# A change to a kernel

A Trainium2 kernel in raw Bass for eight cores. Each change is traced through the code before it is run; then its result is given, and at the end why.

## The inputs

From the reference program:

~~~python
D_MODEL = 1024
BATCH = 8
SEQ = 2048
DEPTH = 1
GRID_W = 64
CTX_LEN = 256
LRU_WIDTH = 1024
LRU_HEADS = 8
LRU_HEAD_DIM = LRU_WIDTH // LRU_HEADS
LRU_C = 8.0
CONV_WIDTH = 4
CONV_PAD_LEFT = 2
CONV_PAD_RIGHT = CONV_WIDTH - 1 - CONV_PAD_LEFT
FOURIER_WIDTH = 512
FOURIER_GROUPS = 4
FOURIER_GROUP_DIM = FOURIER_WIDTH // FOURIER_GROUPS
N_BRANCHES = 2
IN_COLS = 2 * LRU_WIDTH + FOURIER_WIDTH + N_BRANCHES * D_MODEL
D_FF = 4 * D_MODEL
N_MOD = 6
EPS = 1e-6
POS_MAX_PERIOD = 10000.0
def setup_inputs(seed: int = 0) -> dict:
    key = jax.random.key(seed)
    ks = jax.random.split(key, 24)
    f32 = jnp.float32
    nrm = lambda k, shape, fan_in: jax.random.normal(k, shape, f32) * (fan_in ** -0.5)
    u = jax.random.uniform(ks[12], (DEPTH, 2, LRU_WIDTH), f32, minval=0.9, maxval=0.999)
    s = u ** (1.0 / LRU_C)
    lam = jnp.log(s) - jnp.log1p(-s)
    return {
        "x": jax.random.normal(ks[0], (BATCH, SEQ, D_MODEL), f32),
        "c": jax.random.normal(ks[1], (BATCH, D_MODEL), f32),
        "ctx": jax.random.normal(ks[2], (BATCH, CTX_LEN, D_MODEL), f32),
        "c_ctx": jax.random.normal(ks[3], (D_MODEL,), f32),
        "w_mod": nrm(ks[4], (DEPTH, D_MODEL, N_MOD * D_MODEL), D_MODEL),
        "b_mod": 0.01 * jax.random.normal(ks[5], (DEPTH, N_MOD * D_MODEL), f32),
        "g_mix": 1.0 + 0.05 * jax.random.normal(ks[6], (DEPTH, D_MODEL), f32),
        "w_in": nrm(ks[7], (DEPTH, D_MODEL, IN_COLS), D_MODEL),
        "conv_w": nrm(ks[8], (DEPTH, CONV_WIDTH, LRU_WIDTH), CONV_WIDTH),
        "conv_b": 0.01 * jax.random.normal(ks[9], (DEPTH, LRU_WIDTH), f32),
        "w_a": nrm(ks[10], (DEPTH, 2, LRU_HEADS, LRU_HEAD_DIM, LRU_HEAD_DIM), LRU_HEAD_DIM),
        "b_a": 0.01 * jax.random.normal(ks[11], (DEPTH, 2, LRU_WIDTH), f32),
        "w_x": nrm(ks[13], (DEPTH, 2, LRU_HEADS, LRU_HEAD_DIM, LRU_HEAD_DIM), LRU_HEAD_DIM),
        "b_x": 0.01 * jax.random.normal(ks[14], (DEPTH, 2, LRU_WIDTH), f32),
        "lam": lam,
        "w_lru_out": nrm(ks[15], (DEPTH, LRU_WIDTH, D_MODEL), LRU_WIDTH),
        "w_f_out": nrm(ks[16], (DEPTH, FOURIER_WIDTH, D_MODEL), FOURIER_WIDTH),
        "w_out": nrm(ks[17], (DEPTH, D_MODEL, D_MODEL), D_MODEL),
        "g_mlp": 1.0 + 0.05 * jax.random.normal(ks[18], (DEPTH, D_MODEL), f32),
        "w1": nrm(ks[19], (DEPTH, D_MODEL, D_FF), D_MODEL),
        "w2": nrm(ks[20], (DEPTH, D_FF, D_MODEL), D_FF),
        "g_final": 1.0 + 0.05 * jax.random.normal(ks[21], (D_MODEL,), f32),
    }
~~~

## The kernel

This version passes the check below. Parts that the changes do not touch are left out, as marked.

~~~python
import math
import numpy as np
import ml_dtypes
from contextlib import ExitStack
import concourse.bass as bass
import concourse.mybir as mybir
from concourse.bass_utils import run_bass_kernel_spmd
F32 = mybir.dt.float32
BF16 = mybir.dt.bfloat16
AF = mybir.ActivationFunctionType
ALU = mybir.AluOpType
T = 2048
D = 1024
CT = 256
TL = CT + T
XL = TL + CT
EPS = 1e-6
NV = 176
GMOD1, GMOD1C, GMOD2, HGT1 = 0, 8, 16, 24
HBA, HBX, HCS, NQ, QQ, EPSC = 32, 48, 64, 80, 81, 82
V_C, V_CC, V_BM, V_GMIX, V_GMLP, V_CW, V_CB, V_BA, V_BX, V_LAM, V_GF = 0, 8, 16, 64, 72, 80, 112, 120, 136, 152, 168
XOFF = [0] + [CT + b * 512 for b in range(4)]
BLEN = [CT, 512, 512, 512, 512]
DOFF = [XOFF, [T] + [b * 512 for b in range(4)]]
BO = (2, 3, 0, 1)
SUMS = (0, 4, 8, 10, 12, 16)
# ... lines 27 to 35 stand in the diff
W1B = (0, 1, 4, 5)
W2B = (2, 3, 6)
FORD = tuple(range(8)) + tuple(range(16, 32)) + tuple(range(8, 16))
KB = 1024
def build_program():
    nc = bass.Bass("TRN2", target_bir_lowering=False)
    def din(name, shape, dt=F32):
        return nc.dram_tensor(name, shape, dt, kind="ExternalInput").ap()
    x_d = din("x", [4, 128, 8, 512])
    ctx_d = din("ctx", [128, 8, CT])
    pos_d = din("pos", [128, 384])
    vecs_d = din("vecs", [128, NV])
    wma_d = din("wma", [4, 128, 8, 512])
    wmb_d = din("wmb", [16, 128, 2, 8, 128])
    win_d = din("win", [20, 128, 8, 128])
    wg1_d = din("wg1", [4, 128, 2, 8, 128])
    wg2_d = din("wg2", [8, 128, 8, 128])
    wg_d = din("wg", [8, 128, 4, 128])
    wlru_d = din("wlru", [4, 128, 2, 8, 128])
    wfo_d = din("wfo", [8, 128, 4, 128])
    wout_d = din("wout", [2, 128, 4, 8, 128])
    w1_d = din("w1", [8, 128, 4, 8, 128])
    w2_d = din("w2", [8, 128, 32, 128])
    fc_d = din("fc", [128, 256], BF16)
    ct_d = din("ctab", [2, 128, 4, 512], BF16)
    st_d = din("stab", [2, 128, 4, 512], BF16)
    alt_d = din("alt", [128, 2], BF16)
    midrow_d = din("midrow", [1, 512], BF16)
    identf_d = din("identf", [128, 128], F32)
    out_d = nc.dram_tensor("out", [4, 128, 8, 512], F32, kind="ExternalOutput").ap()
    x1_d = nc.dram_tensor("x1_scr", [4, 128, 8, 512], F32, kind="Internal").ap()
    banks = [nc.alloc_psum_tensor("bank%d" % i, [128, 512], F32) for i in range(8)]
# ... lines 68 to 84 left out
    vecs = keep("vecs", [128, NV], F32)
# ... lines 86 to 138 left out
    for d in range(2):
        thr.append(at("thr%d" % d, [128, TL], F32, o))
        aa.append(at("aa%d" % d, [128, TL], F32, o + 4 * TL))
        o += 8 * TL
    mult = [at("mult%d" % d, [128, TL], BF16, o + d * 2 * TL) for d in range(2)]
    o += 4 * TL
    thi = [at("thi%d" % d, [128, TL], BF16, o + d * 2 * TL) for d in range(2)]
    o += 4 * TL
    xc1 = at("xc1", [128, XL], BF16, o)
    o += 2 * XL
    xc = [xc0, xc1]
# ... lines 150 to 208 left out
    pe_u, a_mir, v_fold, v_quad, v_umid = sem("pe_u"), sem("a_mir"), sem("v_fold"), sem("v_quad"), sem("v_umid")
    pe_z, a_z, v_z, pe_zm, a_zm = sem("pe_z"), sem("a_z"), sem("v_z"), sem("pe_zm"), sem("a_zm")
    pe_p, pe_q, pe_ny, a_p, a_ny, v_yf = sem("pe_p"), sem("pe_q"), sem("pe_ny"), sem("a_p"), sem("a_ny"), sem("v_yf")
    pe_f, v_f, p_dg = sem("pe_f"), sem("v_f"), sem("p_dg")
    pe_g, a_g, a_exp, a_sqg, a_mult = (
        sem("pe_g"), sem("a_g"), sem("a_exp"), sem("a_sqg"), sem("a_mult"))
    v_t1, v_bt, v_h, v_hs, v_yl = sem("v_t1"), sem("v_bt"), sem("v_h"), sem("v_hs"), sem("v_yl")
    pe_g2, a_g2, pe_fo, v_t2 = sem("pe_g2"), sem("a_g2"), sem("pe_fo"), sem("v_t2")
    pe_uy, a_uy, pe_mm, v_mm = sem("pe_uy"), sem("a_uy"), sem("pe_mm"), sem("v_mm")
    v_hv2 = sem("v_hv2")
    pe_g1, a_g1, pe_l, v_tm, v_mg = sem("pe_g1"), sem("a_g1"), sem("pe_l"), sem("v_tm"), sem("v_mg")
    p_xp, pe_o, v_x1, a_sq2, v_acc2 = sem("p_xp"), sem("pe_o"), sem("v_x1"), sem("a_sq2"), sem("v_acc2")
    pe_s2, a_rt2, a_rs2, v_xn2, a_h2 = sem("pe_s2"), sem("a_rt2"), sem("a_rs2"), sem("v_xn2"), sem("a_h2")
    pe_1, a_1, v_1 = sem("pe_1"), sem("a_1"), sem("v_1")
    pe_2, v_2, a_sq3, v_acc3 = sem("pe_2"), sem("v_2"), sem("a_sq3"), sem("v_acc3")
    pe_s3, a_rt3, a_rs3, v_fin = sem("pe_s3"), sem("a_rt3"), sem("a_rs3"), sem("v_fin")
    ring, place = [], {}
    def piece(kind, i, s, n):
        place[kind, i] = len(ring)
        ring.append((s, n))
    def piece4(kind, i, bs=range(4)):
        s = {"fo": v_t2, "g2": a_g2, "uy": a_uy}[kind]
        for b in bs:
            piece(kind, 4 * i + b, s, 4 * i + b + 1)
    def mods_before(h, j):
        return sum(sum(m) for m in MODS[:h]) + sum(MODS[h][:j])
    def piece_mod(h, j):
        if MODS[h][j]:
            piece("mod", mods_before(h, j), v_mm, mods_before(h, j) + 1)
    piece4("g2", 0)
    piece4("fo", 0)
# ... lines 240 to 248 stand in the diff
        piece_mod(h, 1)
        if h != 5:
            piece4("fo", h)
        piece_mod(h, 2)
        if h == 6:
            piece4("g2", 7, range(2))
    assert mods_before(7, 2) == 16
    def g1_at(b, dc):
        return 8 * (dc // 4) + 4 * b + dc % 4 if b < 2 else 8 * b + dc
    def g1_bank(i):
        return banks[G1B[i % 6] if i < 16 else 4 + i % 2]
    def yv(h):
        return yt[:, :, h, :]
    def sp_prog(e):
        e.dma_start(out=vecs[:], in_=vecs_d).then_inc(d_vec, 16)
        e.dma_start(out=pos[:], in_=pos_d).then_inc(d_pos, 16)
        e.dma_start(out=identf[:], in_=identf_d).then_inc(d_id, 16)
        def load_x(n):
            for i in range(2):
                e.dma_start(out=xb[n][:, 4 * i:4 * i + 4, :], in_=x_d[BO[n]][:, 4 * i:4 * i + 4, :]).then_inc(d_x[n][i], 16)
        load_x(0)
        load_x(1)
        e.wait_ge(d_wf[1], 16)
        load_x(2)
        load_x(3)
        e.dma_start(out=xcb[:], in_=ctx_d).then_inc(d_ctx, 16)
        e.dma_start(out=fcm[:], in_=fc_d).then_inc(d_four, 16)
        e.dma_start(out=alt[:], in_=alt_d).then_inc(d_four, 16)
        e.dma_start(out=midrow[:], in_=midrow_d).then_inc(d_four, 16)
        e.wait_ge(a_h, AH1[3])
# ... lines 279 to 327 left out
    def pe_prog(e):
        def norm_sum(n, parts):
# ... lines 330 to 333 left out
            for q in parts:
                if 2 <= n < 4:
                    e.wait_ge(v_red, 2 * (n - 2) + q // 2 + 1)
                elif n == 4:
# ... lines 338 to 343 left out
        def in_four(n):
            for g in range(4):
# ... lines 346 to 349 left out
                elif n < 3:
                    e.wait_ge(a_mir, 4 * (n - 1) + g + 1)
                else:
                    e.wait_ge(v_fold, 2 * (g + 1))
                for k in range(8):
                    if g == 0 and n == 0:
                        e.wait_ge(v_hm, k + 1)
                    elif g == 0 and n >= 2 and k >= 6:
                        e.wait_ge(v_hm, 2 * n + k - 1)
                    elif g == 0:
# ... lines 360 to 366 left out
        def in_x(h, b):
# ... lines 368 to 370 left out
            if i >= 2:
                e.wait_ge(v_f, i - 1)
# ... lines 373 to 378 left out
            ins.then_inc(pe_f, 1)
        def conv(h, b):
# ... lines 381 to 384 left out
            e.wait_ge(v_f, max(10 * h + 5, i - 1))
            n = BLEN[b]
# ... lines 387 to 389 left out
            ins.then_inc(pe_f, 1)
        def chan_dft(n):
            g, j = n // 4, n % 4
            e.wait_ge(v_quad, 4 * (g + 1))
            if n >= 2:
                e.wait_ge(a_z if j % 2 == 0 else v_z, n // 2)
            bank = banks[6 + j % 2]
            for i in range(2):
                ts = slice((2 * j + i) * 128, (2 * j + i + 1) * 128)
                e.matmul(bank[:, i * 256:i * 256 + 128], lhsT=ue[g][:, ts], rhs=fcm[:, 0:128], start=True, stop=True)
                ins = e.matmul(bank[:, i * 256 + 128:i * 256 + 256], lhsT=uo[g][:, ts], rhs=fcm[:, 128:256],
                               start=True, stop=True)
            ins.then_inc(pe_z, 1)
        def seq_dft(n):
            g, par = n // 2, n % 2
            e.wait_ge(a_p, n) if n > 0 else e.wait_ge(a_z, 8)
            if n == 0:
                e.wait_ge(v_z, 8)
                e.wait_ge(d_tab[0], 16)
                e.wait_ge(d_tab[1], 16)
            for i in range(4):
                ins = e.matmul(banks[6][:], lhsT=Z[:, 4 * par + i, g, 0:128], rhs=ctab[:, par, i, :], start=i == 0,
                               stop=par == 1 and i == 3)
            if par == 0:
                e.wait_ge(a_zm, 1)
                ins = e.matmul(banks[6][:], lhsT=zmid[0:1, g * 128:(g + 1) * 128], rhs=midrow[0:1, :], start=False, stop=True)
            ins.then_inc(pe_p, 1)
            if n > 0:
                e.wait_ge(v_yf, 2 * n)
            for i in range(4):
                ins = e.matmul(banks[7][:], lhsT=Z[:, 4 * par + i, g, 128:256], rhs=stab[:, par, i, :], start=i == 0,
                               stop=i == 3)
            ins.then_inc(pe_q, 1)
        def seq_middle():
            e.wait_ge(a_p, 8)
            for g in range(4):
                for i in range(4):
                    e.matmul(banks[6][:, g:g + 1], lhsT=Z[:, i, g, 0:128], rhs=alt[:, 0:1], start=i == 0, stop=False)
                ins = e.matmul(banks[6][:, g:g + 1], lhsT=zmid[0:1, g * 128:(g + 1) * 128], rhs=midrow[0:1, 0:1],
                               start=False, stop=True)
            ins.then_inc(pe_ny, 1)
        def gates(h, d, b):
            p = 10 * h + 5 * d + b
            n = BLEN[b]
            if d == 0:
                e.wait_ge(v_f, 10 * h + 5 + b + 1)
                if b == 0:
                    e.wait_ge(d_wgt, 16 * (h + 1))
            for q in range(2):
                if p >= 2:
                    e.wait_ge(a_g, 2 * (p - 2) + q + 1)
                e.matmul(banks[2 * (p % 2) + q][:, 0:n], lhsT=wgt[:, 2 * q + d, :], rhs=xc[h % 2][:, XOFF[b]:XOFF[b] + n],
# ... lines 442 to 448 left out
        def gate2(dc, b):
            if b == 0:
                e.wait_ge(d_wg2, 16 * (dc + 1))
            bank = bank_for("g2", 4 * dc + b)
            for k in range(8):
                ins = e.matmul(bank[:], lhsT=wg2[:, k, :], rhs=hT[:, b, k, :], start=k == 0, stop=k == 7)
            ins.then_inc(pe_g2, 1)
        def four_out(dc, b):
            if b == 0:
                e.wait_ge(d_wfo, 16 * (dc + 1))
            bank = bank_for("fo", 4 * dc + b)
            for k in range(4):
                ins = e.matmul(bank[:], lhsT=wfo[:, k, :], rhs=yfT[:, k, b * 512:(b + 1) * 512], start=k == 0, stop=k == 3)
            ins.then_inc(pe_fo, 1)
        def in_y(h, b):
# ... lines 464 to 468 left out
            bank = bank_for("uy", 4 * h + b)
            for k in range(8):
                ins = e.matmul(bank[:], lhsT=w[:, k, :], rhs=hT[:, b, k, :], start=k == 0, stop=k == 7)
            ins.then_inc(pe_uy, 1)
        def mod_rest(h, j):
            if MODS[h][j] == 0:
                return
            i = mods_before(h, j)
            e.wait_ge(d_wmb, 16 * (i + 1))
            bank = bank_for("mod", i)
            for c in range(2):
                for k in range(8):
                    ins = e.matmul(bank[:, c:c + 1], lhsT=wmb[:, c, k, :], rhs=siluc[:, k:k + 1], start=k == 0, stop=k == 7)
            ins.then_inc(pe_mm, 1)
        def gate1(b, dcs):
            for dc in dcs:
                i = g1_at(b, dc)
                if b == 0 and dc % 2 == 0:
                    e.wait_ge(d_wg1[dc // 2], 16)
                if i >= 16:
                    e.wait_ge(a_g1, i - 1)
                elif i >= 6:
                    e.wait_ge(a_g1, i - 5)
                elif i == 2:
                    e.wait_ge(a_g, 160)
                elif i == 0:
                    e.wait_ge(v_f, 80)
                for k in range(8):
                    ins = e.matmul(g1_bank(i)[:], lhsT=wg1[dc // 4][:, dc % 4, k, :], rhs=hT[:, b, k, :], start=k == 0,
                                   stop=k == 7)
                ins.then_inc(pe_g1, 1)
# ... lines 500 to 534 left out
        def up(b, f):
# ... lines 536 to 541 left out
            elif i == 0:
# ... lines 543 to 549 left out
        def down(p, j):
# ... lines 551 to 556 left out
            elif i == 0:
# ... lines 558 to 565 left out
        def sum3(p):
            cs = PART[p]
            if p == 0:
                e.wait_ge(a_rt2, 4)
            else:
                e.wait_ge(a_rt3, p)
            e.wait_ge(v_acc3, 7 * (p + 1))
            e.matmul(banks[7][:, 0:cs.stop - cs.start], lhsT=ones[:], rhs=acc3[:, cs], start=True, stop=True).then_inc(pe_s3, 1)
        e.wait_ge(v_ones, 1)
        norm_sum(0, range(4))
        norm_sum(1, range(4))
        e.wait_ge(a_pre, 1)
        for b in range(4):
            e.wait_ge(d_wma[b], 16)
            for j in range(4):
                for k in range(8):
                    ins = e.matmul(banks[b][:, 2 * j:2 * j + 2], lhsT=wma[b][:, k, j * 128:(j + 1) * 128],
                                   rhs=siluc[:, k:16:8], start=k == 0, stop=k == 7)
            ins.then_inc(pe_mod, 1)
        in_four(0)
        in_x(0, 0)
        in_four(1)
        norm_sum(2, (2,))
        in_x(0, 1)
        in_four(2)
        in_x(0, 2)
        norm_sum(4, range(4))
        in_four(3)
        in_x(0, 3)
        in_x(0, 4)
        e.wait_ge(d_four, 48)
# ... lines 597 to 604 stand in the diff
                if h == 0:
                    in_x(1, b)
                    for n in ZX[b]:
                        chan_dft(n)
                elif b < 4:
                    in_y(h - 1, b)
            mod_rest(h, 0)
            if h == 0:
                e.wait_ge(v_umid, 4)
                e.wait_ge(v_z, 8)
                for q in range(4):
                    ins = e.matmul(banks[7][0:1, q * 128:(q + 1) * 128], lhsT=umid[:, q:q + 1], rhs=fcm[:, 0:128],
                                   start=True, stop=True)
                ins.then_inc(pe_zm, 1)
                for b in range(5):
                    conv(1, b)
                    if b % 2 == 1:
                        seq_dft(b // 2)
            elif h < 6:
                for b in range(5):
                    conv(h + 1, b)
            elif h == 6:
                for b in range(4):
                    four_out(5, b)
            for b in range(5):
                gates(h, 1, b)
                if b < 4:
                    if h == 0:
                        seq_dft(2 + b)
                    elif h < 7:
                        gate2(h, b)
                    else:
                        in_y(7, b)
            mod_rest(h, 1)
# ... lines 639 to 655 stand in the diff
                gate2(7, 3)
                gate1(0, (2, 3))
            if h != 5:
                for b in range(4):
                    four_out(h, b)
            mod_rest(h, 2)
            if h == 6:
                gate2(7, 0)
                gate2(7, 1)
        gate1(1, range(4))
        gate1(0, range(4, 8))
        gate1(1, range(4, 8))
        lru_out(0)
# ... lines 669 to 677 stand in the diff
        for b in range(4):
            for f in range(32):
                up(b, f)
                if f == 3:
                    if b == 0:
                        sum2(3)
                    else:
                        sum3(b - 1)
            for j in range(8):
                down(b, j)
        for j in range(8):
            down(4, j)
            if j == 1:
                sum3(3)
        sum3(4)
    def act_prog(e):
        def squares(n, q):
            src = xcb if n == 4 else xb[n]
            w = CT if n == 4 else 512
            if n == 4:
                e.wait_ge(d_ctx, 16)
            else:
                e.wait_ge(v_add, 2 * n + q // 2 + 1)
            if n == 4 and q >= 2:
                e.wait_ge(p_tree, q - 1)
            elif 4 * n + q >= 2:
                e.wait_ge(v_tree, 4 * n + q - 1)
            e.activation(out=sq[q % 2][:, :, 0:w], in_=src[:, 2 * q:2 * q + 2, :], func=AF.Square).then_inc(a_sq, 1)
        def root(n):
            w = CT if n == 4 else 512
            e.wait_ge(pe_sum, SUMS[n + 1])
            if n >= 2:
                e.wait_ge(v_xn, 5 * (n - 1))
            e.activation(out=rs[n % 2][:, 0:w], in_=banks[6 + n % 2][:, 0:w], func=AF.Ln, scale=1.0 / D,
                         bias=hv[:, EPSC:EPSC + 1]).then_inc(a_rt, 1)
            e.wait_ge(a_rt, n + 1)
            e.activation(out=rs[n % 2][:, 0:w], in_=rs[n % 2][:, 0:w], func=AF.Exp, scale=-0.5).then_inc(a_rs, 1)
        def modulate(n, ks):
            if n == 1:
                e.wait_ge(v_hv, 2)
            for k in ks:
                e.wait_ge(v_xn, 5 * n + XNK[k] + 1)
                if n == 4:
                    e.activation(out=hcT[:, k, :], in_=xcb[:, k, :], func=AF.Identity,
                                 scale=hv[:, GMOD1C + k:GMOD1C + k + 1], bias=modC[:, k:k + 1]).then_inc(a_h, 1)
                else:
                    e.activation(out=hT[:, BO[n], k, :], in_=xb[n][:, k, :], func=AF.Identity,
                                 scale=hv[:, GMOD1 + k:GMOD1 + k + 1], bias=modL[:, k:k + 1]).then_inc(a_h, 1)
        def mirror(n, g):
            i = 4 * n + g
            e.wait_ge(pe_u, i + 1)
            if n == 0:
                e.activation(out=mir[g][:, 1024:1025], in_=banks[i % 4][:, 0:1], func=AF.Identity)
            e.activation(out=mir[g][:, n * 512:(n + 1) * 512], in_=banks[i % 4][:], func=AF.Identity).then_inc(a_mir, 1)
        def x_out(b):
            e.wait_ge(pe_f, b + 1)
            if b == 0:
# ... lines 735 to 740 stand in the diff
            e.activation(out=Z[:, 2 * j:2 * j + 2, g, :], in_=banks[6][:].rearrange("p (a b) -> p a b", a=2),
                         func=AF.Identity).then_inc(a_z, 1)
        def gates(h, d, b):
            col = d * 8 + h
            if h > 0 and b == 0:
                e.wait_ge(v_bt, 2 * (h - 1) + d + 1)
            n = BLEN[b]
            do = DOFF[d][b]
            p = 10 * h + 5 * d + b
            e.wait_ge(pe_g, 2 * p + 1)
            e.activation(out=thr[d][:, do:do + n], in_=banks[2 * (p % 2)][:, 0:n], func=AF.Tanh, scale=0.5,
                         bias=hv[:, HBA + col:HBA + col + 1]).then_inc(a_g, 1)
            e.wait_ge(pe_g, 2 * p + 2)
            e.activation(out=thi[d][:, do:do + n], in_=banks[2 * (p % 2) + 1][:, 0:n], func=AF.Tanh, scale=0.5,
                         bias=hv[:, HBX + col:HBX + col + 1]).then_inc(a_g, 1)
        def decay(h, d):
            col = d * 8 + h
            if h > 0:
                e.wait_ge(v_h, 2 * (h - 1) + d + 1)
            e.wait_ge(a_g, 20 * h + 10 * d + 10)
            e.activation(out=aa[d][:], in_=thr[d][:], func=AF.Exp, scale=hv[:, HCS + col:HCS + col + 1],
                         bias=hv[:, HCS + col:HCS + col + 1]).then_inc(a_exp, 1)
        def square(h, d):
            e.wait_ge(a_exp, 2 * h + d + 1)
            e.activation(out=thr[d][:], in_=aa[d][:], func=AF.Square).then_inc(a_sqg, 1)
        def root_gate(h, d):
            e.wait_ge(a_sqg, 2 * h + d + 1)
            if h > 0:
                if d == 0:
                    e.wait_ge(v_hs, h)
                else:
                    e.wait_ge(v_yl, h)
            e.activation(out=mult[d][:], in_=thr[d][:], func=AF.Sqrt, scale=hv[:, NQ:NQ + 1],
                         bias=hv[:, QQ:QQ + 1]).then_inc(a_mult, 1)
        def gate2(dc, b):
            i = 4 * dc + b
            if dc > 0:
                e.wait_ge(v_t2, i - 3)
            e.wait_ge(pe_g2, i + 1)
            e.activation(out=g2b[:, b, :], in_=banks[6 + place["g2", i] % 2][:], func=AF.Tanh, scale=0.5).then_inc(a_g2, 1)
# ... lines 781 to 785 left out
        def gate1(b, dcs):
            for dc in dcs:
                i = g1_at(b, dc)
                if b >= 2:
                    e.wait_ge(v_tm, 8 * (b - 2) + dc + 1)
                elif b == 1 and dc == 0:
                    e.wait_ge(a_mult, 16)
                e.wait_ge(pe_g1, i + 1)
                e.activation(out=g1[b % 2][:, G1S[dc], :], in_=g1_bank(i)[:], func=AF.Tanh, scale=0.5).then_inc(a_g1, 1)
# ... lines 795 to 806 left out
        def norm2(b):
# ... lines 808 to 810 left out
            e.activation(out=rs2[:], in_=banks[6 + b % 2][:], func=AF.Ln, scale=1.0 / D,
                         bias=hv[:, EPSC:EPSC + 1]).then_inc(a_rt2, 1)
# ... lines 813 to 815 left out
        def modulate2(b, k):
            e.wait_ge(v_xn2, 8 * b + k + 1)
            e.activation(out=hT[:, b, k, :], in_=xn2[k % 2][:], func=AF.Identity, scale=hv[:, GMOD2 + k:GMOD2 + k + 1],
                         bias=modL[:, 24 + k:25 + k]).then_inc(a_h2, 1)
# ... lines 820 to 838 left out
        def root3(p):
            cs = PART[p]
            e.wait_ge(pe_s3, p + 1)
            e.activation(out=sq3[:, cs], in_=banks[7][:, 0:cs.stop - cs.start], func=AF.Ln, scale=1.0 / D,
                         bias=hv[:, EPSC:EPSC + 1]).then_inc(a_rt3, 1)
# ... lines 844 to 846 left out
        e.activation(out=siluc[:], in_=vecs[:, 0:16], func=AF.Silu).then_inc(a_pre, 1)
        e.activation(out=hv[:, HCS:HCS + 16], in_=vecs[:, V_LAM:V_LAM + 16], func=AF.Exp, scale=-1.0).then_inc(a_pre, 1)
        e.wait_ge(a_pre, 2)
        e.activation(out=hv[:, HCS:HCS + 16], in_=hv[:, HCS:HCS + 16], func=AF.Ln, bias=1.0).then_inc(a_pre, 1)
        e.wait_ge(v_pre, 1)
        for q in range(4):
            squares(0, q)
        root(0)
        for q in range(4):
            squares(1, q)
        root(1)
        modulate(1, range(8))
        for g in range(4):
            mirror(0, g)
        squares(2, 0)
        squares(2, 1)
        x_out(0)
        squares(2, 2)
        squares(2, 3)
        for g in range(4):
            mirror(1, g)
        root(2)
        squares(3, 0)
        squares(3, 1)
        modulate(2, range(6))
        squares(3, 2)
        squares(3, 3)
        x_out(1)
        for q in range(4):
            squares(4, q)
        root(3)
        modulate(3, range(6))
        root(4)
        x_out(2)
# ... lines 881 to 888 stand in the diff
            e.wait_ge(pe_p, n + 1)
            e.activation(out=psb[n % 2][:], in_=banks[6][:], func=AF.Identity).then_inc(a_p, 1)
        for h in range(8):
            for b in range(5):
# ... lines 893 to 900 stand in the diff
            if h < 7:
                decay(h, 0)
                if h == 0:
                    p_out(0)
                square(h, 0)
            if h == 0:
                p_out(1)
            for b in range(5):
                gates(h, 1, b)
                if b < 4 and h == 0:
                    p_out(2 + b)
                elif b < 4 and h < 7:
                    gate2(h, b)
                elif b < 4:
                    gelu(7, b)
            if h == 7:
                decay(7, 0)
                gate1(0, (0, 1))
                square(7, 0)
            decay(h, 1)
            if h == 0:
                p_out(6)
            if h == 7:
                gate2(7, 2)
                gate2(7, 3)
            square(h, 1)
            if h == 0:
                p_out(7)
                e.wait_ge(pe_ny, 1)
                e.activation(out=yfT[:, :, 1024:1025], in_=banks[6][:, 0:4].rearrange("p (a b) -> p a b", b=1),
                             func=AF.Identity).then_inc(a_ny, 1)
            if h == 7:
                gate1(0, (2, 3))
            root_gate(h, 0)
            root_gate(h, 1)
            if h == 6:
                gate2(7, 0)
                gate2(7, 1)
            if h == 0:
                e.wait_ge(v_yf, 16)
                for b in range(4):
                    gate2(0, b)
        gate1(1, range(4))
        gate1(0, range(4, 8))
        gate1(1, range(4, 8))
        gate1(2, range(8))
        for b in range(3):
            squares2(b)
            norm2(b)
            for k in range(8):
                modulate2(b, k)
# ... lines 952 to 958 stand in the diff
                relu(b, f)
                if b == 0 and f == 5:
                    norm2(3)
                if b == 0 and 6 <= f < 14:
                    modulate2(3, f - 6)
                if b > 0 and f == 5:
                    root3(b - 1)
            for j in range(8):
                square3(b, j)
        for j in range(8):
            square3(4, j)
            if j == 1:
                root3(3)
        root3(4)
    def rev(t):
        return bass.AP(t, TL - 1, [[TL, 128], [-1, TL]])
    def vec_prog(e):
        def add_pos(n, i):
            b = BO[n]
            e.wait_ge(d_pos, 16)
            e.wait_ge(d_x[n][i], 16)
            rows = bass.AP(pos, 8 * b, [[384, 128], [32, 4], [1, 8], [0, 64]])
            cols = bass.AP(pos, 128, [[384, 128], [64, 4], [0, 8], [1, 64]])
            v = xb[n][:, 4 * i:4 * i + 4, :].rearrange("p k (r c) -> p k r c", r=8)
            e.tensor_tensor(out=v, in0=v, in1=rows if i == 0 else cols, op=ALU.add).then_inc(v_add, 1)
        def tree(n, q):
            e.wait_ge(a_sq, 4 * n + q + 1)
            if n > 0 and q == 0:
                e.wait_ge(pe_sum, SUMS[n])
            e.tensor_tensor(out=red[q][:], in0=sq[q % 2][:, 0, :], in1=sq[q % 2][:, 1, :],
# ... lines 989 to 1012 left out
        def fold(n, g):
            b = BO[n]
            i = 4 * n + g
            bank = banks[i % 4]
# ... lines 1017 to 1021 left out
            first, mirrored = bank[:, 0:1], m[:, at0:at0 + 1]
# ... lines 1023 to 1029 left out
            e.tensor_tensor(out=(eh if b else el)[g][:], in0=bank[:], in1=back, op=ALU.add).then_inc(v_fold, 1)
            e.tensor_tensor(out=(oh if b else ol)[g][:], in0=bank[:], in1=back, op=ALU.subtract).then_inc(v_fold, 1)
        def quad(g):
            e.wait_ge(v_fold, 8 + 2 * (g + 1))
            cos_high = bass.AP(eh[g], 511, [[512, 128], [-1, 511]])
            sin_high = bass.AP(oh[g], 511, [[512, 128], [-1, 511]])
            e.tensor_tensor(out=ue[g][:, 1:512], in0=el[g][:, 1:512], in1=cos_high, op=ALU.add).then_inc(v_quad, 1)
            e.tensor_tensor(out=ue[g][:, 513:1024], in0=el[g][:, 1:512], in1=cos_high, op=ALU.subtract).then_inc(v_quad, 1)
            e.tensor_tensor(out=uo[g][:, 1:512], in0=ol[g][:, 1:512], in1=sin_high, op=ALU.subtract).then_inc(v_quad, 1)
            e.tensor_tensor(out=uo[g][:, 513:1024], in0=ol[g][:, 1:512], in1=sin_high, op=ALU.add).then_inc(v_quad, 1)
        def x_out(h, b):
            i = 10 * h + b
            e.wait_ge(pe_f, i + 1)
            dst = uxcp[:, 2:2 + CT] if b == 4 else uxp[:, 2 + BO[b] * 512:2 + (BO[b] + 1) * 512]
            e.tensor_copy(out=dst, in_=banks[4 + i % 2][:, 0:CT if b == 4 else 512]).then_inc(v_f, 1)
        def conv_out(h, b):
            i = 10 * h + 5 + b
            n = BLEN[b]
            cb = vecs[:, V_CB + h:V_CB + h + 1]
            bank = banks[4 + i % 2]
            e.wait_ge(pe_f, i + 1)
            ins = e.tensor_scalar(out=xc[h % 2][:, XOFF[b]:XOFF[b] + n], in0=bank[:, 0:n], scalar1=cb, scalar2=None,
                                  op0=ALU.add)
            if b == 0:
                ins = e.tensor_scalar(out=xc[h % 2][:, TL:TL + n], in0=bank[:, 0:n], scalar1=cb, scalar2=None, op0=ALU.add)
            ins.then_inc(v_f, 1)
        def z_out(n):
            g, j = n // 4, n % 4
            e.wait_ge(pe_z, n + 1)
            e.tensor_copy(out=Z[:, 2 * j:2 * j + 2, g, :],
                          in_=banks[7][:].rearrange("p (a b) -> p a b", a=2)).then_inc(v_z, 1)
        def y_four(n):
# ... lines 1062 to 1066 left out
            e.tensor_tensor(out=yfT[:, g, par:1024:2], in0=psb[n % 2][:], in1=banks[7][:], op=ALU.add).then_inc(v_yf, 1)
            j0 = 1 - par
            back = bass.AP(yfT, g * T + T - par - 2 * j0, [[4 * T, 128], [-2, 512 - j0]])
            e.tensor_tensor(out=back, in0=psb[n % 2][:, j0:512], in1=banks[7][:, j0:512], op=ALU.subtract).then_inc(v_yf, 1)
        def gate_x(h, d):
            e.wait_ge(a_g, 20 * h + 10 * d + 10)
            e.wait_ge(v_f, 10 * h + 10)
            e.scalar_tensor_tensor(out=thi[d][:], in0=thi[d][:], scalar=1.0,
                                   in1=xc[h % 2][:, 0:TL] if d == 0 else xc[h % 2][:, CT:XL],
# ... lines 1076 to 1090 left out
        def both(h):
            e.wait_ge(v_h, 2 * h + 2)
            e.tensor_tensor(out=mult[1][:, 0:T], in0=mult[0][:, CT:TL], in1=mult[1][:, 0:T], op=ALU.add).then_inc(v_hs, 1)
# ... lines 1094 to 1104 left out
        def mod_rest(h, j):
            if MODS[h][j] == 0:
                return
            i = mods_before(h, j)
            c0 = 16 + 2 * i
            e.wait_ge(pe_mm, i + 1)
            e.tensor_tensor(out=modL[:, c0:c0 + 2], in0=banks[6 + place["mod", i] % 2][:, 0:2],
                            in1=vecs[:, V_BM + c0:V_BM + c0 + 2], op=ALU.add).then_inc(v_mm, 1)
# ... lines 1113 to 1172 left out
        def final(p, js):
            cs = PART[p]
            e.wait_ge(a_rs3, p + 1)
            for j in js:
                xx = x2a[min(p, 3)] if j < 4 else x2b
                e.scalar_tensor_tensor(out=xx[:, j % 4, cs], in0=xx[:, j % 4, cs], scalar=vecs[:, V_GF + j:V_GF + j + 1],
# ... lines 1179 to 1184 left out
        e.tensor_scalar(out=hv[:, HBA:HBA + 16], in0=vecs[:, V_BA:V_BA + 16], scalar1=0.5, scalar2=None, op0=ALU.mult)
        e.tensor_scalar(out=hv[:, HBX:HBX + 16], in0=vecs[:, V_BX:V_BX + 16], scalar1=0.5, scalar2=None, op0=ALU.mult)
# ... lines 1187 to 1193 left out
        normalise(0)
        reduce(1)
        normalise(1)
        for b in range(4):
            vb = V_BM + 4 * b
            e.wait_ge(pe_mod, b + 1)
            e.tensor_tensor(out=modL[:, 4 * b:4 * b + 4], in0=banks[b][:, 0:8:2], in1=vecs[:, vb:vb + 4], op=ALU.add)
            e.tensor_tensor(out=modC[:, 4 * b:4 * b + 4], in0=banks[b][:, 1:8:2], in1=vecs[:, vb:vb + 4],
                            op=ALU.add).then_inc(v_mod, 1)
        e.wait_ge(v_mod, 4)
        e.scalar_tensor_tensor(out=hv[:, GMOD1:GMOD1 + 8], in0=modL[:, 8:16], scalar=1.0, in1=vecs[:, V_GMIX:V_GMIX + 8],
                               op0=ALU.add, op1=ALU.mult).then_inc(v_hv, 1)
        e.scalar_tensor_tensor(out=hv[:, GMOD1C:GMOD1C + 8], in0=modC[:, 8:16], scalar=1.0,
                               in1=vecs[:, V_GMIX:V_GMIX + 8], op0=ALU.add, op1=ALU.mult).then_inc(v_hv, 1)
        modulate(0, range(8))
        add_pos(2, 0)
        add_pos(2, 1)
        reduce(2)
        add_pos(3, 0)
        add_pos(3, 1)
        normalise(2)
        modulate(2, (6, 7))
        reduce(3)
        fold(2, 0)
        fold(2, 1)
        normalise(3)
        modulate(3, (6, 7))
        fold(2, 2)
        fold(2, 3)
        normalise(4)
# ... lines 1224 to 1241 stand in the diff
        for h in range(8):
            if h > 1:
                scan(h - 1, 0)
            mod_rest(h, 0)
            if h < 6:
                for b in range(5):
                    conv_out(h + 1, b)
                    if h == 0 and b % 2 == 1:
                        y_four(b // 2)
            if h == 6:
                for b in range(4):
                    four_out(5, b)
            if h > 0:
                scan(h - 1, 1)
                both(h - 1)
                y_lru(h - 1)
            gate_x(h, 0)
            if h == 0:
                for n in range(2, 6):
                    y_four(n)
            mod_rest(h, 1)
            for b in range(2):
                if h < 6:
                    x_out(h + 2, b)
                if h == 6:
                    conv_out(7, b)
            if h == 0:
                y_four(6)
            gate_x(h, 1)
# ... lines 1271 to 1277 stand in the diff
            if h == 0:
                scale_x(0, 0)
                scale_x(0, 1)
                scan(0, 0)
            if h != 5:
                for b in range(4):
                    four_out(h, b)
            mod_rest(h, 2)
            if h > 0:
                scale_x(h, 0)
                if h == 7:
                    scan(7, 0)
                scale_x(h, 1)
        scan(7, 1)
        both(7)
        y_lru(7)
        e.wait_ge(v_mm, 16)
        e.scalar_tensor_tensor(out=hv[:, GMOD2:GMOD2 + 8], in0=modL[:, 32:40], scalar=1.0, in1=vecs[:, V_GMLP:V_GMLP + 8],
                               op0=ALU.add, op1=ALU.mult)
        e.tensor_scalar(out=hv[:, HGT1:HGT1 + 8], in0=modL[:, 16:24], scalar1=0.5, scalar2=None,
                        op0=ALU.mult).then_inc(v_hv2, 1)
        e.wait_ge(v_hv2, 1)
        for b in range(4):
            merge(b)
            if b > 0:
                for k in range(5, 8):
                    normalise2(b - 1, k)
            residual(b)
        for b in range(4):
            for f in range(32):
# ... lines 1308 to 1319 left out
    def pool_prog(e):
# ... lines 1321 to 1332 left out
        def load_x(h):
            if h > 0:
                e.wait_ge(pe_f, 10 * (h - 1) + 5)
# ... lines 1336 to 1352 left out
        def diag(h):
# ... lines 1354 to 1356 left out
            else:
                e.wait_ge(pe_f, 10 * h)
            for k in range(4):
                e.tensor_scalar(out=dg[:, k, :], in0=identf[:], scalar1=vecs[:, V_CW + k * 8 + h:V_CW + k * 8 + h + 1],
# ... lines 1361 to 1383 left out
        diag(1)
        load_x(2)
        for h in range(8):
            if h == 7:
                e.wait_ge(pe_f, 80)
                e.dma_start(out=wg1[0][:, 0:2, :, :], in_=wg1_d[0]).then_inc(d_wg1[0], 16)
                e.wait_ge(v_t1, 14)
                e.dma_start(out=wg1[0][:, 2:4, :, :], in_=wg1_d[1]).then_inc(d_wg1[1], 16)
            elif h > 0:
                load_y(h)
                if MODS[h][0]:
                    load_mod(mods_before(h, 1))
            if h < 6:
                diag(h + 2)
            if h == 6:
                load_fo(6)
            if h < 7:
                load_gates(h + 1)
            if 0 < h < 7:
                load_g2(h + 1)
            if MODS[h][1]:
                load_mod(mods_before(h, 2))
            if h < 5:
                load_x(h + 3)
            if h == 5:
                e.wait_ge(pe_f, 75)
                e.dma_start(out=wx[:], in_=win_d[15]).then_inc(d_wx, 16)
            if h == 0:
                e.wait_ge(pe_ny, 1)
                load_y(0)
# ... lines 1414 to 1420 stand in the diff
            e.dma_start(out=wg1[1][:, 2 * i:2 * i + 2, :, :], in_=wg1_d[2 + i]).then_inc(d_wg1[2 + i], 16)
        e.wait_ge(v_t2, 32)
        e.wait_ge(pe_uy, 32)
        for i in range(4):
            e.dma_start(out=wlru[i // 2][:, 2 * (i % 2):2 * (i % 2) + 2, :, :], in_=wlru_d[i]).then_inc(d_wlru[i], 16)
        e.wait_ge(v_h, 15)
        e.wait_ge(a_mult, 16)
        for i in range(2):
            e.dma_start(out=wout[:, 4 * i:4 * i + 4, :, :], in_=wout_d[i]).then_inc(d_wout[i], 16)
        e.wait_ge(d_pos2, 16)
        def load_up(b):
            for i in range(2):
                e.dma_start(out=w1[:, 8 * b + 4 * i:8 * b + 4 * i + 4, :, :], in_=w1_d[2 * b + i]).then_inc(d_w1[2 * b + i], 16)
        for b in range(4):
            e.wait_ge(d_xp[b], 32)
            add_pos(xp[b], b)
            if b == 3:
                e.wait_ge(d_x1s[1], 32)
                e.wait_ge(v_xn2, 16)
                load_up(0)
                e.wait_ge(v_mg, 24)
                load_up(2)
        e.wait_ge(v_mg, 32)
        load_up(3)
        for j in range(8):
            if j == 2:
                e.wait_ge(pe_o, 32)
                e.wait_ge(v_xn2, 32)
                e.wait_ge(d_x1s[2], 32)
                e.wait_ge(d_x1s[3], 32)
                load_up(1)
# ... lines 1452 to 1502 left out
def kernel(x, c, ctx, c_ctx, w_mod, b_mod, g_mix, w_in, conv_w, conv_b, w_a, b_a, w_x, b_x,
# ... lines 1504 to 1535 left out
    for b in range(B):
# ... lines 1537 to 1539 left out
        m["vecs"] = np.ascontiguousarray(np.concatenate([_fm(c[b])] + common_cols, axis=1))
        assert m["vecs"].shape == (128, NV)
# ... lines 1542 to 1549 left out
~~~

## The check

Each version is built for the chip and then run in the instruction-level simulator with its race detector on. The run must end, and the outputs must be finite and agree with the reference within bounds. A version can fail by a data race, a semaphore race, a deadlock, NaN or inf, wrong values, a read of memory that it has not written, or a refusal by the build. The simulator fills memory that was never written with NaN and refuses most reads of bytes that still belong to an earlier tile.

## Change 1, to the kernel above

~~~diff
--- before.py
+++ after.py
@@ -27,9 +27,8 @@
 AH1 = (0, 0, 8, 14, 20)
 XN = (0, 1, 2, 4, 6, 8)
 XNK = (0, 1, 2, 2, 3, 3, 4, 4)
-ZC = ((0,), (1,), (2, 3), (4, 5), (6, 7))
-ZX = ((8, 9), (10, 11), (12, 13), (14, 15), ())
-MODS = ((0, 0, 1), (1, 1, 1), (1, 1, 1), (1, 1, 1), (1, 1, 1), (1, 1, 1), (0, 0, 0), (0, 0, 0))
+ZX = ((0, 1, 2), (3, 4, 5), (6, 7, 8, 9), (10, 11, 12), (13, 14, 15))
+MODS = ((0, 0, 1), (1, 1, 1), (1, 1, 0), (1, 1, 0), (1, 1, 0), (1, 1, 0), (1, 1, 1), (1, 0, 0))
 G1S = (4, 5, 6, 7, 0, 1, 2, 3)
 G1B = (4, 5, 0, 1, 2, 3)
 PART = (slice(0, 512), slice(0, 512), slice(0, 512), slice(0, 256), slice(256, 512))
@@ -240,9 +239,9 @@
     piece_mod(0, 2)
     for h in range(1, 8):
         piece4("uy", h - 1)
+        piece_mod(h, 0)
         if h == 7:
             piece4("uy", 7)
-        piece_mod(h, 0)
         if h == 6:
             piece4("fo", 5)
         piece4("g2", h, range(2 if h == 7 else 0, 4))
@@ -597,8 +596,7 @@
         e.wait_ge(a_rt, 5)
         for b in range(5):
             conv(0, b)
-            for n in ZC[b]:
-                chan_dft(n)
+        e.wait_ge(v_fold, 16)
         for h in range(8):
             for b in range(5):
                 gates(h, 0, b)
@@ -639,17 +637,20 @@
             if h < 6:
                 for b in range(5):
                     in_x(h + 2, b)
-                    if h == 0 and b % 2 == 1:
-                        seq_dft(6 + b // 2)
+                    if h == 0 and 1 <= b < 3:
+                        seq_dft(5 + b)
+                    if h == 0 and b == 2:
+                        seq_middle()
+                        e.wait_ge(a_ny, 1)
+                        e.wait_ge(v_yf, 16)
+                        gate2(0, 0)
+                        gate2(0, 1)
             if h == 6:
                 for b in range(5):
                     conv(7, b)
             if h == 0:
-                seq_middle()
-                e.wait_ge(a_ny, 1)
-                e.wait_ge(v_yf, 16)
-                for b in range(4):
-                    gate2(0, b)
+                gate2(0, 2)
+                gate2(0, 3)
             if h == 7:
                 gate1(0, (0, 1))
                 gate2(7, 2)
@@ -669,9 +670,10 @@
         gate1(2, range(8))
         out_proj(0)
         lru_out(1)
-        gate1(3, range(8))
+        gate1(3, range(4))
         out_proj(1)
         lru_out(2)
+        gate1(3, range(4, 8))
         out_proj(2)
         lru_out(3)
         out_proj(3)
@@ -735,6 +737,16 @@
                 e.wait_ge(p_zero, 4)
             dst = uxcp[:, 2:2 + CT] if b == 4 else uxp[:, 2 + BO[b] * 512:2 + (BO[b] + 1) * 512]
             e.activation(out=dst, in_=banks[4 + b % 2][:, 0:CT if b == 4 else 512], func=AF.Identity).then_inc(v_f, 1)
+        def conv_out(h, b):
+            i = 10 * h + 5 + b
+            n = BLEN[b]
+            cb = vecs[:, V_CB + h:V_CB + h + 1]
+            bank = banks[4 + i % 2]
+            e.wait_ge(pe_f, i + 1)
+            ins = e.activation(out=xc[h % 2][:, XOFF[b]:XOFF[b] + n], in_=bank[:, 0:n], func=AF.Identity, bias=cb)
+            if b == 0:
+                ins = e.activation(out=xc[h % 2][:, TL:TL + n], in_=bank[:, 0:n], func=AF.Identity, bias=cb)
+            ins.then_inc(v_f, 1)
         def z_out(n):
             g, j = n // 4, n % 4
             e.wait_ge(pe_z, n + 1)
@@ -881,8 +893,8 @@
         modulate(4, range(8))
         x_out(3)
         x_out(4)
-        for n in range(0, 8, 2):
-            z_out(n)
+        for b in range(5):
+            conv_out(0, b)
         def p_out(n):
             if n >= 2:
                 e.wait_ge(v_yf, 2 * (n - 1))
@@ -893,8 +905,10 @@
                 gates(h, 0, b)
                 if h > 0 and b < 4:
                     gelu(h - 1, b)
-                elif b < 4:
-                    z_out(ZX[b][0])
+                elif h == 0:
+                    for n in ZX[b]:
+                        if n % 2 == 0:
+                            z_out(n)
             if h == 0:
                 e.wait_ge(pe_zm, 1)
                 e.activation(out=zmid[:], in_=banks[7][0:1, :], func=AF.Identity).then_inc(a_zm, 1)
@@ -952,7 +966,9 @@
                 if b == 0 and k >= 5:
                     gate1(3, (k - 5,))
             if b == 0:
-                gate1(3, range(3, 8))
+                gate1(3, (3,))
+            if b == 1:
+                gate1(3, range(4, 8))
         squares2(3)
         for b in range(4):
             for f in range(32):
@@ -1224,18 +1240,13 @@
         for g in range(4):
             fold(3, g)
         quad(0)
+        quad(1)
         for b in range(5):
-            conv_out(0, b)
-            if b == 1:
-                quad(1)
-            for n in ZC[b]:
-                if n % 2 == 1:
-                    z_out(n)
-        quad(2)
-        for b in range(5):
+            if b == 0:
+                e.wait_ge(v_f, 10)
             x_out(1, b)
-            if b == 1:
-                quad(3)
+            if b < 2:
+                quad(2 + b)
             for n in ZX[b]:
                 if n % 2 == 1:
                     z_out(n)
@@ -1271,7 +1282,7 @@
             for b in range(2, 5):
                 if h < 6:
                     x_out(h + 2, b)
-                if h == 0 and b == 3:
+                if h == 0 and b == 2:
                     y_four(7)
                 if h == 6:
                     conv_out(7, b)
@@ -1414,7 +1425,7 @@
                 load_g2(1)
             if h < 7 and h != 5:
                 load_fo(h + 1)
-            if MODS[h][2] and mods_before(h + 1, 0) < 16:
+            if MODS[h][2]:
                 load_mod(mods_before(h + 1, 0))
         e.wait_ge(pe_fo, 32)
         for i in range(2):
~~~

### Trace

1. Hunks in order.
 - ZC is removed, ZX regrouped over five trips, and MODS redistributed.
 - In the ring, `piece_mod(h, 0)` moves ahead of `uy` 7.
 - PE loses the ZC transforms and gains `e.wait_ge(v_fold, 16)`.
 - PE at h=0 issues `seq_dft(6)`, `seq_dft(7)`, `seq_middle` and `gate2(0, 0..1)` inside the `in_x(2, b)` loop.
 - PE splits `gate1(3, ...)` around `out_proj(1)` and `lru_out(2)`.
 - ScalarE gains `conv_out` (banks 4/5, xc[0], v_f), takes z_out from the new ZX, and splits gate1(3).
 - VectorE loses `conv_out(0, b)`, gains a wait on v_f 10, and moves the quads and `y_four(7)`.
 - Pool drops the `< 16` test.

2. v_f now has ten ScalarE increments: `x_out` gives 1..5 and `conv_out(0, b)` gives 6..10. Can a VectorE increment mix with them? The first is `x_out(1, 0)`, behind `e.wait_ge(v_f, 10)`. So 11 onward come strictly later. PE `conv(0, b)` has i=5..9 and waits max(5, i-1)=5,5,6,7,8. `gates(0, 0, b)` waits 6..10, and `in_x(1, b)` waits 9..13. Each value has one producer order. For b=0 only the second activation increments; the Trainium skill's PSUM page calls ScalarE's queue strict FIFO, and its engine-attached update fires on completion. Closed.

3. Operands of the new activation: PSUM fp32 in, bf16 SBUF out, `bias=cb` a [128,1] fp32 column of vecs. The Trainium skill's ScalarE page allows scale and bias per partition. `vecs` is already read by `siluc` at the start of the ScalarE stream. Bank: i=5 gives bank 5, i=9 gives bank 5, the same expression as PE's conv convention. Legal.

4. May gates(0,0,0) hit banks 0/1 while folds still read them? Removing ZC removed a v_quad wait that had implied the folds. VectorE folds only n=2,3, two increments for each of four g, so the total is 16. `e.wait_ge(v_fold, 16)` stands before the h loop, which closes the banks. Quads no longer precede the first gates, but quads read SBUF only. An overlap of thr with el/eh, or of xc0 with mir, lies in omitted allocation lines. In the old order quad(2) and quad(3) could already run beside gates(0,0,0).

5. ZX by hand. PE issues transforms 0..15 once, in order. ScalarE evens are 0,2 | 4 | 6,8 | 10,12 | 14; VectorE odds are 1 | 3,5 | 7,9 | 11 | 13,15. chan_dft(2) waits a_z 1, chan_dft(9) waits v_z 4, and chan_dft(15) waits v_z 7. Each equals the earlier evacuations of that bank.
 Quads: chan_dft(4) in trip 1 needs v_quad 8, and quad(1) precedes the loop. chan_dft(8) in trip 2 needs 12, from quad(2) after x_out(1,0). chan_dft(12) in trip 3 needs 16, from quad(3) after x_out(1,1). None of those x_outs needs a later transform. Bank 6 before chan_dft(0) is free through `e.wait_ge(a_rt, 5)`; bank 7 too. No cycle.

6. Fourier tail. PE: in_x(2,1), seq_dft(6), in_x(2,2), seq_dft(7), seq_middle, waits a_ny 1 and v_yf 16, gate2(0,0), gate2(0,1), in_x(2,3). VectorE: x_out(2,0), x_out(2,1), y_four(6), gate_x(0,1), x_out(2,2), y_four(7), x_out(2,3).
 seq_dft(7) needs v_yf 14, from y_four(6). gate_x(0,1) needs a_g 20, issued before. y_four(7) needs only seq_dft(7) and p_out(7). ScalarE p_out(7) needs v_yf 12. It then waits pe_ny, which PE issues before blocking. All progress.

7. Does gate2(0,0) now sit before the pe_f 25 that Pool's `load_x(3)` waits for, and is its weight loaded after that? In the loop Pool issues `load_g2(h + 1)` only for 0<h<7 and load_g2(1) at h=0. Thus weight 0 is not loaded in the loop's printed part; its loader is in omitted lines, and the printed loop holds no later load of it. gate2(0,2) waits on the ring for a_g2 1, from ScalarE gate2(0,0) after v_yf 16. Closed as far as printed.

8. MODS count: 1, then 3 (4), then four rows of 2 (12), then 3 (15), then 1 (16). The assertion holds. Pool loads: h=0 loads 1; h=1 loads 2,3,4; h=2 loads 5,6; h=5 loads 11,12; h=6 loads 13,14,15; h=7 takes the first branch and loads none. No index 16 is requested, and every later index is loaded once. At h=6 PE runs mod 12, then 13 after gates(6,1), then 14 after four_out(6). Pool's load_fo(6) sits between loads 13 and 14, before PE needs it. Mod 15 runs in h=7.

9. Ring order. h=7 on PE: in_y(6), mod 15, in_y(7), gate2(7,2..3), four_out(7). New ring: uy 6, mod, uy 7, g2, fo. Equal. h=6: uy 5, mod 12, fo 5, g2 6, mod 13, fo 6, mod 14, g2 7 first half. PE has the same order, so bank parity agrees. VectorE mod_rest(7,0) precedes scan(6,1); PE reaches mod 15 using ScalarE gelu and v_bt 13, already given by scale_x(6,0). `e.wait_ge(v_mm, 16)` guards the use of modL.

10. Does the longer life of wmb collide with wg1[0], loaded after pe_f 80, before mod 15? The addresses are omitted. That wait matches the last conv, so it plainly frees wx, uxp or dg; overlap with wmb is not shown.

11. gate1(3). i=24..31 in banks 4/5, waiting a_g1 i-1. PE i=28 waits 27 and i=29 waits 28, which ScalarE gives at b=0 by gate1(3,3). i=30 waits 29, which ScalarE gives only after norm2(1) and modulate2(1, 0..7).
 Is there a cycle? modulate2(1,7) needs normalise2(1,7), after merge(2). merge(2) needs lru_out(2), issued before gate1(3,4). norm2(1) needs sum2(1), whose place is omitted. In the old order gate1(3,2) already needed norm2(0) with only out_proj(0) and lru_out(1) issued, so sum2(0) lies in one of them. The same helper one block on puts sum2(1) before gate1(3,4). ScalarE waits v_tm 13..16 for these slots, from merge(1). merge(3) comes after residual(2), whose out_proj(2) follows PE gate1(3,7). Acyclic on that reading.

12. wg1[1] (dc 4..7) and hT[3] are read later. Pool's load_up(0) waits v_xn2 16 and load_up(2) waits v_mg 24. Both used to follow all of gate1(3), because lru_out(2) came after it on PE. Now v_mg 24 implies only gate1(3, 0..3). If w1 covers wg1[1] in those blocks, this is a data race. The placement of w1 and wg1 is omitted, so it remains an open risk, not a shown fault. load_up(3) at v_mg 32 and load_up(1) at pe_o 32 follow everything.

13. Weighing. Counts, ring order and semaphore ownership all close on printed lines. Deadlock seems unlikely. The open risk is a data race by overlay: first w1 over wg1[1], then wmb or xc0. The riskiest printed access, the gates' writes to banks 0..3, is closed by `e.wait_ge(v_fold, 16)`. The forecast is a pass, with a race as the alternative.

Verdict before the run: it passes the check (chance of passing: 69 in 100).

### Result

The version passed the check. It also gave the right result on a Trainium2 chip.

## Why change 1 passed

A near version failed with a data race:

~~~text
PsumBankConflict: PSUM bank conflict (core 0): PE WRITE(bank0) and the earlier DVE READ(bank0) both use PSUM bank 0, partitions 0-31, and nothing orders them: the earlier instruction is DVE instruction #106 and engine PE is only synchronized with DVE instructions through #102.
Prior Instruction I-8100 : DVE TensorTensor out=[dt.float32@oh0_96_set:[[512, 128], [1, 512]]] in=[dt.float32@bank0_set:[[512, 128], [1, 512]], dt.float32@mir0_71_set+512:[[1032, 128], [-1, 512]]] op=AluOpType.subtract  update:S[v_fold]++1
[cut]
~~~

From that version to this one:

~~~diff
--- before.py
+++ after.py
@@ -240,7 +240,7 @@
     for h in range(1, 8):
         piece4("uy", h - 1)
+        piece_mod(h, 0)
         if h == 7:
             piece4("uy", 7)
-        piece_mod(h, 0)
         if h == 6:
             piece4("fo", 5)
@@ -597,4 +597,5 @@
         for b in range(5):
             conv(0, b)
+        e.wait_ge(v_fold, 16)
         for h in range(8):
             for b in range(5):
~~~

The weak place is PE's first gate matmul. `gates(0, 0, 0)` has p = 0, so it writes `banks[0]` and no `a_g` wait applies. `fold(3, 0)` has i = 12 and reads the same bank.

In the earlier kernel VectorE's `conv_out(0, b)`, issued after the folds, raised `v_f`, and `chan_dft(0)` waited on `v_quad`. Both ordered the folds before the gates. The change gives `conv_out` to ScalarE and moves the transforms behind the gates, so neither does. `in_four(3)` waits for at most 2 × 4 = 8 on `v_fold`, which covers only the n = 2 folds.

The added `e.wait_ge(v_fold, 16)` replaces them: two folds × four g × two increments = 16.

The near version lacks that line. It also places `piece_mod(h, 0)` after `uy` 7 in the ring, but that changes the ring only at h=7, long after `gates(0, 0, 0)`, so that difference cannot make or remove this conflict on bank 0. Its message names the `oh0` subtract on bank 0 against `mir0`, which is the second of the two operations of `fold(3, 0)` that raise `v_fold`, count 10. PE was ordered only through #102, and the read is #106. The printed part of the message does not name the PE writer. The evacuations of `in_x` and `conv` read banks 4 and 5, so `gates(0, 0, 0)` is the first PE write to bank 0 after `in_four(3)`.

The PSUM page of the Trainium skill gives the rule: two engines on one bank and quadrant must be ordered. The detector applies it by bank and partitions.

The trace in hindsight. The forecast was right. Step 4 decided it: it asked whether the gates could reach banks 0 and 1 during the folds, and closed on 16. It named the lost `v_quad` wait but not the lost `v_f` ordering from VectorE's `conv_out`.

Steps 4, 7, 10, 11 and 12 leaned on left-out placements, loaders or helper order; step 10's "plainly frees wx, uxp or dg" was a guess. In the simulator, the pass settles the open overlays of `w1` on `wg1[1]`, `wmb` on `wg1[0]` and `xc0`: the passing version shows no race there. The chip's right result is separate evidence.

To carry over. When an evacuation moves to another engine, or work is moved later on the PE queue, list what its semaphore waits had also ordered, such as earlier reads of the PSUM banks that PE writes next, and check that a wait still covers the last of them.
